# A change to a kernel

A Trainium2 kernel in raw Bass. Each change is traced through the code before it is run; then its result is given, and at the end why.

## The inputs

From the reference program:

~~~python
D_MODEL = 1024
BATCH = 1
SEQ = 256
DEPTH = 1
HEAD_DIM = 64
N_HEADS_A = 8
N_KV_A = 2
GQA_GROUP = N_HEADS_A // N_KV_A
N_HEADS_B = 8
WIDTH_A = N_HEADS_A * HEAD_DIM
WIDTH_B = N_HEADS_B * HEAD_DIM
KV_WIDTH_A = N_KV_A * HEAD_DIM
IN_WIDTH = WIDTH_A + 2 * KV_WIDTH_A + 3 * WIDTH_B
D_FF = 2816
CONV_WIDTH = 3
GRID_W = 64
ROPE_THETA = 10000.0
ROPE_AXIS_DIM = HEAD_DIM // 2
Q_BLOCK = 128
DIL_BLOCK = 64
DILATED_PATTERNS = ((128, 1), (512, 4), (2048, 16))
NORM_EPS = 1e-6
NEG_INF = -1e30
DEPTH_2 = 2
CTX_LEN = 256
ATT_HEADS = 8
ATT_HEAD_DIM = 64
ATT_QK_DIM = ATT_HEADS * 2 * ATT_HEAD_DIM
ATT_V_DIM = ATT_HEADS * 2 * ATT_HEAD_DIM
ROPE_BASE = 10000.0
ROPE_PAIRS = ATT_HEAD_DIM // 4
SSD_D_INNER = 2 * D_MODEL
SSD_HEAD_DIM = 64
SSD_HEADS = SSD_D_INNER // SSD_HEAD_DIM
SSD_GROUPS = 8
SSD_STATE = 128
SSD_CONV = 5
SSD_CHUNK = 128
SSD_CONV_DIM = SSD_D_INNER + 2 * SSD_GROUPS * SSD_STATE
D_FF_2 = 4 * D_MODEL
N_BRANCH = 2
N_MOD = 6
_drawn_inputs = setup_inputs
def setup_inputs(seed=0):
    out = dict(first_inputs(seed))
    for name, value in second_inputs(seed + 1).items():
        if name != "x":
            out[name + "_2"] = value
    return out
def setup_inputs(seed=0):
    import zlib
    import numpy as np
    out = dict(_drawn_inputs(seed))
    spreads = {}
    factors = {'conv_b': 4.52,
     'norm_mix_g_2': 4.553,
     'conv_b_2': 8.0,
     'ssd_d_2': 8.0,
     'ssd_norm_g_2': 7.683,
     'lambda_q1_2': 4.79,
     'lambda_k1_2': 8.0,
     'lambda_q2_2': 8.0,
     'lambda_k2_2': 8.0,
     'attn_subln_g_2': 8.0}
    for name, (base, spread) in spreads.items():
        noise = np.random.default_rng([zlib.crc32(name.encode()), seed]).standard_normal(out[name].shape)
        drawn = base * np.exp(spread * noise) if base else spread * noise
        out[name] = __import__('jax').numpy.asarray(drawn.astype(out[name].dtype))
    for name, factor in factors.items():
        out[name] = (out[name] * factor).astype(out[name].dtype)
    return out
~~~

## The kernel

This version passes the check below. Parts that the changes do not touch are left out, as marked.

~~~python
from contextlib import ExitStack, contextmanager
import numpy as np
import concourse.bass as bass
from concourse import mybir
F32 = mybir.dt.float32
F32R = mybir.dt.float32r
ALU = mybir.AluOpType
ACT = mybir.ActivationFunctionType
AX = mybir.AxisListType
P = 128
SEQ = 256
T = 2 * SEQ
D = 1024
KT = D // P
LT = SEQ // P
TT = T // P
HD = 64
HEADS = 8
D_FF = 2816
FFT = D_FF // P
# ... lines 21 to 25 left out
GW = GH * HD
# ... lines 27 to 30 left out
N_MOD = 48
SLOTS = 4
SLAB = 2048
# ... lines 34 to 36 left out
    ident = (i == j).astype(np.float32)
# ... lines 38 to 69 left out
    def skip(self, sem, k=1):
        self.n[sem.name] = self.n.get(sem.name, 0) + k
# ... lines 72 to 76 left out
    def made(self, sem, k=1):
        self.skip(sem, k)
        return sem, k
    def need(self, sem, k=1):
        self.skip(sem, k)
        return sem, self.value(sem)
# ... lines 83 to 85 left out
    def loop(self, times, per):
        with self.eng.Fori(0, times) as i:
            start = dict(self.n)
            self.i, self.per = i, {s.name: k for s, k in per}
            yield i
            for name, n in self.n.items():
                moved = n - start.get(name, 0)
                assert moved == self.per.get(name, 0), (name, moved)
            for name, k in self.per.items():
                self.n[name] = start.get(name, 0) + k * times
            self.i, self.per = None, {}
def two_blocks(nc, a, const, out):
    with ExitStack() as ctx:
# ... lines 99 to 102 left out
        PS = ctx.enter_context(nc.psum_tensor("PS", [P, 8, 512], F32))
        n_const = const.shape[1]
        K = sb("constants", [P, n_const])
# ... lines 106 to 120 left out
        R = ctx.enter_context(nc.sbuf_tensor("rounded", [P, n_work], F32R))
# ... lines 122 to 129 left out
        ident, heads, ones, turn1, turn2, t_gt, t_lt, t_le, t_ge = (
            K[:, n * P:(n + 1) * P] for n in range(9))
        at = 9 * P
# ... lines 133 to 136 left out
        by_cond = K[:, at + 2 * LT * SEQ:at + 2 * LT * SEQ + 2]
# ... lines 138 to 165 left out
        def dcol(name, j, i):
            return V[:, bass.ds(i + (rows[name] + j), 1)]
# ... lines 168 to 172 left out
        cact = sb("cact", [P, KT, 32])
        ctan = sb("ctan", [P, KT, 2])
        craw = sb("craw", [P, KT, 2])
        mod = sb("mod", [P, N_MOD, 2])
        mod_in = sb("mod_in", [P, N_MOD, 2])
# ... lines 178 to 182 left out
        stat = sb("stat", [P, 256])
# ... lines 184 to 192 left out
        slot_loaded = [sem(f"slot_loaded{s}") for s in range(SLOTS)]
        mod_ready = sem("mod_ready")
        mod_copied = sem("mod_copied")
        mod_turned = sem("mod_turned")
        mod_read = sem("mod_read")
        tile_ready = sem("tile_ready")
        act_freed = sem("act_freed")
        dve_freed = sem("dve_freed")
# ... lines 201 to 204 left out
        dve_step = sem("dve_step")
# ... lines 206 to 208 left out
        vec_ready, lam_sum, lam_exp, cond_tanh, cond_ready, mods_ready = map(
            sem, ("vec_ready", "lam_sum", "lam_exp", "cond_tanh", "cond_ready", "mods_ready"))
        head_sq, head_ms, head_rms, head_normed, rot_ready, rot_done = map(
            sem, ("head_sq", "head_ms", "head_rms", "head_normed", "rot_ready", "rot_done"))
        s_ready, max_ready, p_ready, a_ready, t_ready, at_ready, o_ready, o_done = map(
            sem, ("s_ready", "max_ready", "p_ready", "a_ready", "t_ready", "at_ready", "o_ready", "o_done"))
        y_summed, tok_rms, tok_scaled = map(sem, ("y_summed", "tok_rms", "tok_scaled"))
        conv_mid, taps_done, gate_act = map(sem, ("conv_mid", "taps_done", "gate_act"))
# ... lines 217 to 224 left out
        split_ready = sem("split_ready")
        round_ready = sem("round_ready")
# ... lines 227 to 232 left out
        slab_loaded, slab_freed, slab_used, first_slab = [], [], [], {}
# ... lines 234 to 245 left out
        w_in, w_out, w_up, w_down = (tiles(a[n]) for n in ("w_in", "w_out", "w_up", "w_down"))
        def of_layer(name, l):
            return tiles(a[name][l])
        def slot(s, kt, width):
            return ring[:, s, 0:kt * width].rearrange("p (k n) -> p k n", k=kt)
        raw1 = view(big1, 0, 14, SEQ)
# ... lines 252 to 255 left out
        mix1 = view(mid_a, 0, KT, SEQ)
        cv1 = view(big2, 0, 2, 2, SEQ)
# ... lines 258 to 261 left out
        mod_rows = rot2
        o2 = view(mid_o, 0, TT, D)
        prob = view(big2, 0, 2, 2 * T)
        amat = view(big2, 4 * T, 2, T)
        amatT = view(big2, 6 * T, 2, T)
        atmp = view(big2, 8 * T, 2, T)
# ... lines 268 to 278 left out
        def by_layer(name, tiles_n, at=0):
# ... lines 280 to 286 left out
        hm_hi = [view(R, AT["mid_v"], KT, T), view(R, AT["mid_v"], KT, SEQ)]
        hm_lo = view(R, AT["hT"], KT, T)
        ffn_hi, ffn_lo = view(R, AT["big1"], FFT, SEQ), view(R, AT["big2"] + 8 * SEQ, FFT, SEQ)
        up_at, up_rest_at, down_at = slabs_at("mid_o"), slabs_at("mid_a"), slabs_at("mid_a", "mid_o")
        hid_hi, hid_lo = ([view(R, AT[big], YT, T), view(R, AT[big], HIDT, SEQ)] for big in ("big1", "big2"))
        chan = [view(mid_o, 4 * T * n, 4, T) for n in range(2)]
        at = 9 * P
# ... lines 294 to 313 left out
        B_STATES = [3, 2, 1]
        HF = {3: 0, 0: 1, 1: 2}
        HB = {2: 3, 1: 4, 0: 5}
# ... lines 317 to 322 stand in the diff
            done = slab_freed
            loaded = [0] * SLOTS
            total = [0]
            def booked(freed_at, n=1, used_at=None):
                s = len(done) % SLOTS
                loaded[s] += 16 * n
                slab_loaded.append((slot_loaded[s], loaded[s]))
                done.append(freed_at)
                slab_used.append(used_at or freed_at)
            sp.dma_start(K[:, 0:3 * P], const[:, 0:3 * P]).then_inc(const_loaded, 16)
            sp.dma_start(xin[:, 0:LT, :], a["x"][0].rearrange("(t p) d -> p t d", p=P)).then_inc(x_loaded, 16)
            sp.dma_start(xin[:, LT:TT, :], a["ctx_2"][0].rearrange("(t p) d -> p t d", p=P)).then_inc(x_loaded, 16)
            sp.wait_ge(vec_loaded, 16 * (len(pieces) + 8))
            sp.dma_start(K[:, 3 * P:], const[:, 3 * P:]).then_inc(tables_loaded, 16)
            mods = [0]
            def freed(slab):
                if slab >= SLOTS:
                    sp.wait_ge(*done[slab - SLOTS])
            def load(parts, tiles_after):
                s = len(done) % SLOTS
                freed(len(done))
                for dst, src in parts(s):
                    sp.dma_start(dst, src).then_inc(slot_loaded[s], 16)
                booked((tile_ready, total[0] + tiles_after), len(parts(s)))
            def load_mods(ada):
                s = len(done) % SLOTS
                freed(len(done))
                j = mods[0] % (N_MOD // 2)
                sp.dma_start(slot(s, KT, 256), ada[:, :, j * 256:(j + 1) * 256]).then_inc(slot_loaded[s], 16)
                mods[0] += 1
                booked((mod_ready, mods[0]))
            def slabs(n, kt, width, src, tiles_done, body=SLOTS, parts=None):
                parts = parts or (lambda s, j: [(slot(s, kt, width), src(j))])
                turns = n // body
# ... lines 357 to 359 left out
                if turns >= 3:
                    slope = tiles_done(2 * body) - tiles_done(body)
                    s0 = len(done) - body
                    with sp.Fori(1, turns) as i:
                        for q in range(body):
                            s = (s0 + q) % SLOTS
                            sp.wait_ge(tile_ready, i * slope + (total[0] + tiles_done(body + q - SLOTS + 1) - slope))
                            for dst, part in parts(s, i * body + q):
                                sp.dma_start(dst, part).then_inc(slot_loaded[s], 16)
                    for j in range(body, body * turns):
                        booked((tile_ready, total[0] + tiles_done(j + 1)), len(parts(0, 0)))
# ... lines 371 to 377 stand in the diff
                            s = (s0 + 2 * q + m) % SLOTS
                            wait(q, m)
                            if m == 0:
                                for dst, src in parts(s, j + q):
                                    sp.dma_start(dst, src).then_inc(slot_loaded[s], 16)
                            else:
                                sp.dma_start(slot(s, KT, 256), ada[:, :, bass.ds(j * 256 + (m0 + q) * 256, 256)])\
                                    .then_inc(slot_loaded[s], 16)
                s0, m0 = len(done), mods[0] % (N_MOD // 2)
# ... lines 387 to 398 stand in the diff
            def wide(w, c0, n, per=2):
                slabs(n, KT, 256, lambda j: w[:, :, bass.ds(j * 256 + c0, 256)], lambda j: per * j)
            wide(w_in, 0, 2)
            slabs(1, KT, 256, None, lambda j: 2 * j, parts=lambda s, j: [
                (slot(s, KT, 256)[:, :, n * HD:(n + 1) * HD], w_in[:, :, 512 + HD * (n // 2):576 + HD * (n // 2)])
# ... lines 404 to 417 stand in the diff
                slabs(2, halves, P, lambda j: w_down[:, halves * j:halves * (j + 1), n * P:(n + 1) * P],
                      lambda j: (j + 1) // 2)
            for l in range(LAYERS):
                wi = of_layer("w_in_2", l)
                first_slab["q", l] = len(done)
# ... lines 423 to 444 left out
                with sp.Fori(1, GROUPS) as g:
                    for q in range(4):
                        s = (s0 + q) % SLOTS
                        sp.wait_ge(tile_ready, g * per_group + (total[0] + after[q] - per_group))
# ... lines 449 to 461 left out
                if l == 0:
                    ada = of_layer("ada_w_2", l + 1)
# ... lines 464 to 483 left out
        def _(pe):
# ... lines 485 to 490 left out
            def ring_wait(sem):
                _, v = c.need(sem)
# ... lines 493 to 498 left out
            def bodies(n, body, work, per):
                turns = n // body
# ... lines 501 to 508 left out
                        work(j, 0)
            def weights(k=16):
                s = slab[0] % SLOTS
                slab[0] += 1
# ... lines 513 to 518 stand in the diff
                for k in range(KT):
                    g = slice(32 * (k % 4), 32 * (k % 4) + 32)
                    mm = pe.matmul(PS[g, b, 0:256], cact[:, k, :], w[:, k, :], start=(k < 4), stop=(k >= 4))
                mm.then_inc(*c.made(mod_ready))
                n = mods[0] % (N_MOD // 2)
                mods[0] += 1
                if n or c.i is not None:
                    mod_columns(n - 1)
            def mod_columns(n):
                pe.wait_ge(*c.need(mod_copied))
                if n > 0:
                    pe.wait_ge(*c.need(mod_read))
                for m in range(2):
                    mm = pe.matmul(PS[:, 7, 2 * m:2 * m + 2], mod_rows[:, n % 2, m * P:(m + 1) * P], by_cond,
                                   start=True, stop=True)
                mm.then_inc(*c.made(mod_turned))
            def mods_end():
                mod_columns(N_MOD // 2 - 1)
                c.skip(mod_read)
            splits = [0]
            def split_weights(hi_at, lo_at, kt, width, k):
                s, n = slab[0] % SLOTS, splits[0]
                slab[0] += 1
                splits[0] += 1
                c.skip(slot_loaded[s], k)
# ... lines 544 to 550 stand in the diff
                def work(j, i):
                    if rest:
                        w_hi, w_lo = split_weights(hi_at, lo_at, kt, width, 16 * loads)
                        passes = [(w_hi, rhs), (w_hi, rest), (w_lo, rhs)]
                    else:
                        passes = [(slot(weights(16 * loads), kt, width), rhs)]
                    half = j % halves
                    for m in range(per_slab):
                        b = tile[0] % 4
                        if half == 0:
                            ring_wait(freed)
                        for k in range(kt):
                            for n_pass, (w, x) in enumerate(passes):
                                mm = pe.matmul(PS[:, b, 0:cols], w[:, k, m * P:(m + 1) * P], x(half * kt + k),
                                               start=(half == 0 and k == 0 and n_pass == 0),
                                               stop=(half == halves - 1 and k == kt - 1 and n_pass == len(passes) - 1))
                        if half == halves - 1:
# ... lines 568 to 574 stand in the diff
                    kinds += [loads] + [1] * (j in with_mods)
                n_mods = len(kinds) - body
                assert len(kinds) % SLOTS == 0 or n // body < 2
                per = [(slot_loaded[(s0 + q) % SLOTS], 16 * sum(kinds[q::SLOTS])) for q in range(SLOTS)]
                per += [(tile_ready, moved), (freed, moved), (mod_ready, n_mods)]
                per += [(q, n_mods) for q in (mod_copied, mod_turned, mod_read)]
                bodies(n, body, work, per + [(split_ready, body)] * (rest is not None))
                if n // body >= 2:
                    mods[0] += n_mods * (n // body - 1)
                ring_end(freed)
            def to_tokens(n, width, n_tok, freed, parts=None, hi_at=None):
                ring_begin(freed)
                def work(j, i):
# ... lines 588 to 592 left out
                    for t in range(n_tok):
                        b = tile[0] % 4
                        ring_wait(freed)
                        for k in range(KT):
                            for n_pass, (x, w) in enumerate(passes):
                                mm = pe.matmul(PS[:, b, 0:width], x[:, k, t * P:(t + 1) * P], w[:, k, :],
                                               start=(k == 0 and n_pass == 0),
                                               stop=(k == KT - 1 and n_pass == len(passes) - 1))
                        mm.then_inc(*c.made(tile_ready))
# ... lines 602 to 605 left out
            def norm(cols):
                for k in range(KT):
                    pe.wait_ge(*c.need(squares))
                    mm = pe.matmul(PS[:, 4, 0:cols], ones, hT[:, k, 0:cols], start=(k == 0), stop=(k == KT - 1))
# ... lines 610 to 614 left out
            def turn(parts):
# ... lines 616 to 618 left out
                for n, src in enumerate(parts):
                    mm = pe.transpose(PS[0:src.shape[1], b, n * P:n * P + src.shape[0]], src,
# ... lines 621 to 651 left out
            for n in range(3):
                pe.matmul(PS[:, 4 + n, :], turn1, raw1[:, 2 * n:2 * n + 2, :], start=True, stop=True).then_inc(*c.made(rot_ready))
# ... lines 654 to 656 left out
                head_squares(n)
            to_tokens(1, 256, LT, act_freed)
            c.skip(head_rms, 4)
            def scores1(u):
# ... lines 661 to 681 stand in the diff
                if u == n_u - 1:
                    pe.wait_ge(*c.need(at_ready))
                if u >= 1:
                    pe.wait_ge(*c.need(o_done))
                for e in range(2):
                    h = 2 * hp + e
                    v0 = HD * (h // 4) if kind == "A" else P + HD * h
                    for t in range(LT):
                        mm = pe.matmul(PS[:, 7, e * HD:(e + 1) * HD],
                                       amatT[:, u % 2, (e * LT + t) * P:(e * LT + t + 1) * P],
# ... lines 692 to 724 stand in the diff
            stage()
            for l in range(LAYERS):
                norm(T)
                pe.wait_ge(*c.need(shifted, 2 * KT))
# ... lines 729 to 736 left out
                for n in range(2 * KT):
                    src = qT[l] if n < KT else kT
# ... lines 739 to 746 left out
                def scores2(u):
                    h, q = units[u]
                    k0, nk = (0, T) if q < LT else (SEQ, SEQ)
                    if u >= 3:
                        pe.wait_ge(*c.need(p_ready, 2))
                    for e in range(2):
                        r = slice(e * HD, (e + 1) * HD)
                        mm = pe.matmul(PS[:, 2 * (u % 3) + e, 0:nk], qT[l][r, h, q * P:(q + 1) * P], kT[r, h, k0:k0 + nk],
                                       start=True, stop=True)
                    mm.then_inc(*c.made(s_ready))
                def outputs2(u):
# ... lines 758 to 763 left out
                    for n in range(nt):
                        mm = pe.matmul(PS[:, 7, 0:P], amatT[:, u % 2, n * P:(n + 1) * P],
                                       v2[:, k0 + n, h * P:(h + 1) * P], start=(n == 0), stop=(n == nt - 1))
                    mm.then_inc(*c.made(o_ready))
                n_u = len(units)
# ... lines 769 to 785 left out
                to_features(4, lambda k: att_hi[l][:, k, :], q_cols, dve_freed, rest=lambda k: att_lo[l][:, k, :],
                            hi_at=mix_at[l])
# ... lines 788 to 790 left out
                for t in range(TT):
                    for m, lhs, r0, n in ((0, t_gt, 0, 32), (32, t_le, 0, 32), (64, t_lt, 32, 32), (96, t_ge, 32, 32),
                                          (128, ones, 0, 64)):
                        mm = pe.matmul(PS[:, t, m:m + n], lhs, dta[:, t, r0:r0 + n], start=True, stop=True)
# ... lines 795 to 802 left out
                def product(n):
# ... lines 804 to 813 left out
                    if n < 4:
                        m = P if n == 3 else 0
                        for k in range(KT):
                            for w, x in ((w_hi, hs_hi), (w_hi, hs_lo), (w_lo, hs_hi)):
                                mm = pe.matmul(PS[:, b, :], w[:, k, m:m + P], x[:, k, :], start=(k == 0 and x is hs_hi and w is w_hi),
                                               stop=(k == KT - 1 and w is w_lo))
                    else:
                        for t in range(2):
                            t0 = (2 * (n - 4) + t) * P
                            for k in range(KT):
                                for w, x in ((w_hi, hs_hi), (w_hi, hs_lo), (w_lo, hs_hi)):
                                    mm = pe.matmul(PS[:, b, t * GW:(t + 1) * GW], x[:, k, t0:t0 + P], w[:, k, :],
# ... lines 826 to 952 left out
        def _(act):
# ... lines 954 to 984 left out
            def round_slab(slabs, n, at, size=SLAB):
                if n >= len(slabs):
                    return
                act.wait_ge(*slab_loaded[slabs[n]])
                if n >= len(at):
                    act.wait_ge(*slab_used[slabs[n - len(at)]])
                round_part(n, at, slabs[n], size)
# ... lines 992 to 1019 left out
            def unload_head(j):
                b = tile[0] % 4
                tile[0] += 1
                act.wait_ge(*c.need(tile_ready))
                act.activation(sq1[:, j, :], PS[:, b, 0:SEQ], ACT.Square).then_inc(*c.made(head_sq))
                act.activation(raw1[:, j, :], PS[:, b, 0:SEQ], ACT.Copy).then_inc(*c.made(act_freed))
            def head_roots(n):
                act.wait_ge(*c.need(head_ms))
                act.activation(sq1[:, 2 * n:2 * n + 2, :], PS[:, 4 + n % 4, :].rearrange("p (a b) -> p a b", a=2), ACT.Sqrt,
                               scale=1.0 / HD, bias=eps[:, 0:1]).then_inc(*c.made(head_rms))
# ... lines 1030 to 1042 left out
            for t in range(LT):
                unload(v1[:, t:t + 1, P + 256:P + 512], 256)
            def exp1(u):
                act.wait_ge(*c.need(max_ready))
# ... lines 1047 to 1053 stand in the diff
                        ins.then_inc(*c.made(p_ready))
            def weightsT(u, n):
                act.wait_ge(*c.need(t_ready))
                if u >= 2:
                    act.wait_ge(*c.need(o_ready))
                act.activation(amatT[:, u % 2, 0:n], PS[:, 6, 0:n], ACT.Copy).then_inc(*c.made(at_ready))
            n_u = len(UNITS1)
# ... lines 1061 to 1067 left out
            act.wait_ge(*c.need(o_done, n_u))
            for t in range(LT):
                for e in range(2):
                    act.activation(junk[:, 0:512], o1[:, t, e * 512:(e + 1) * 512], ACT.Square,
                                   accum_out=stat[:, 128 + 2 * t + e:129 + 2 * t + e]).then_inc(*c.made(act_step))
                    act.wait_ge(*c.sofar(act_step))
            act.activation(stat[:, 136:140], stat[:, 128:132], ACT.Sqrt, scale=1.0 / 512, bias=eps[:, 0:1])\
                .then_inc(*c.made(tok_rms))
            c.skip(tok_scaled, 2 * LT)
            for f in range(KT):
                turned_to(mix1[:, f, :], SEQ, col("outa_norm_g", f) if f < 4 else col("outb_norm_g", f - 4))
# ... lines 1079 to 1085 stand in the diff
                act.wait_ge(*c.need(scaled))
                act.activation(hm_hi[1][:, k, :], hT[:, k, 0:SEQ], ACT.Copy).then_inc(*c.made(hi_ready))
            round_slab(ups, 1, up_at)
            c.skip(lo_ready, KT)
            c.skip(dve_freed, KT)
            tile0 = tile[0]
            def taps(j, at, ahead=None):
# ... lines 1093 to 1117 stand in the diff
            tile[0] += 2 * FFT
            passed(KT)
            c.skip(dve_freed, 2 * FFT + KT)
            stage()
            for l in range(LAYERS):
# ... lines 1123 to 1132 left out
                for k in range(KT):
                    for e in range(2):
                        act.wait_ge(*c.need(scaled))
                        h = hT[:, k, e * SEQ:(e + 1) * SEQ]
                        act.activation(h, h, ACT.Identity, bias=mod[:, k, e:e + 1]).then_inc(*c.made(shifted))
# ... lines 1138 to 1180 left out
                n_u = len(units)
# ... lines 1182 to 1390 left out
        def _(dve):
# ... lines 1392 to 1397 left out
            def settle(sem=None):
                dve.wait_ge(*c.sofar(sem or dve_step))
            def step(ins):
                return ins.then_inc(*c.made(dve_step))
# ... lines 1402 to 1417 left out
            def next_tile():
                b = tile[0] % 4
                tile[0] += 1
                dve.wait_ge(*c.need(tile_ready))
# ... lines 1422 to 1432 left out
            mods = [0]
            def copy_mods(j):
                n = mods[0] % (N_MOD // 2)
                mods[0] += 1
                dve.wait_ge(*c.need(mod_ready))
# ... lines 1438 to 1443 stand in the diff
                    .then_inc(*c.made(mod_read))
            dve.memset(eps[:, :], EPS).then_inc(*c.made(vec_ready))
            dve.wait_ge(small_loaded, 16 * 9 * LAYERS)
# ... lines 1447 to 1470 left out
            dve.tensor_scalar(cact[:, :, 0:2], craw[:, :, :], 0.5, None, ALU.mult).then_inc(*c.made(cond_ready))
# ... lines 1472 to 1491 left out
            for n in range(3):
                dve.wait_ge(*c.need(rot_ready))
                t2 = rot1[:, n, :].rearrange("p (a b) -> p a b", a=2)
                src = raw1[:, 2 * n:2 * n + 2, :]
# ... lines 1496 to 1498 left out
                dve.tensor_tensor(src, src, t2, ALU.add).then_inc(*c.made(rot_done))
            for n in range(3, 7):
                norm_heads(n)
            n_u = len(UNITS1)
            def max1(u):
# ... lines 1504 to 1517 stand in the diff
            def weights1(u):
                kind, hp, q = UNITS1[u]
                dve.wait_ge(*c.need(p_ready))
                if u >= 2:
                    dve.wait_ge(*c.need(t_ready))
                src = prob[:, u % 2, 0:T]
# ... lines 1524 to 1531 stand in the diff
                        ins = dve.scalar_tensor_tensor(out=dst[:, r], in0=src[:, r], scalar=1.0, in1=times_seen[q],
                                                       op0=ALU.mult, op1=ALU.mult, accum_out=rs[:, e:e + 1])
                        if e:
                            ins.then_inc(*c.made(a_ready))
                    settle(a_ready)
                    step(dve.reciprocal(stat[:, 160 + 2 * u:162 + 2 * u], rs))
            def out1(u):
                kind, hp, q = UNITS1[u]
                dve.wait_ge(*c.need(o_ready))
                c0 = (0 if kind == "A" else 512) + 2 * hp * HD
                dve.tensor_tensor(o1[:, q, c0:c0 + 2 * HD].rearrange("p (a b) -> p a b", a=2),
# ... lines 1543 to 1554 stand in the diff
            step(dve.reciprocal(stat[:, 144:148], stat[:, 136:140]))
            settle()
            settle(o_done)
            for t in range(LT):
                for e in range(2):
                    h = o1[:, t, e * 512:(e + 1) * 512]
                    dve.tensor_scalar(h, h, stat[:, 144 + 2 * t + e:145 + 2 * t + e], None, ALU.mult).then_inc(*c.made(tok_scaled))
# ... lines 1562 to 1576 stand in the diff
                        dve.wait_ge(*c.need(conv_mid))
                        c.skip(tile_ready)
                        cv = cv1[:, j, e, :]
                        step(dve.scalar_tensor_tensor(out=cv[:, 1:SEQ], in0=PS[:, b, 0:SEQ - 1],
                                                      scalar=dcol("conv_w", 22 * e + j, i * 2), in1=cv[:, 1:SEQ],
                                                      op0=ALU.mult, op1=ALU.add))
                        settle()
                        dve.scalar_tensor_tensor(out=cv[:, 0:SEQ - 1], in0=PS[:, b, 1:SEQ],
                                                 scalar=dcol("conv_w", 88 + 22 * e + j, i * 2), in1=cv[:, 0:SEQ - 1],
                                                 op0=ALU.mult, op1=ALU.add).then_inc(*c.made(taps_done))
                    dve.wait_ge(*c.need(gate_act))
                    settle(taps_done)
                    n = bass.ds(i * 2 + j, 1)
                    bg, bv = ((tile0 + 2 * j + e) % 4 for e in range(2))
                    step(dve.tensor_tensor(ffn_hi[:, n, :], PS[:, bg:bg + 1, 0:SEQ], cv1[:, j, 1:2, :], ALU.mult))
                    dve.tensor_tensor(PS[:, bv, 0:SEQ], PS[:, bg, 0:SEQ], cv1[:, j, 1, :], ALU.mult).then_inc(*c.made(dve_freed))
                    settle()
# ... lines 1594 to 1602 stand in the diff
                dve.tensor_tensor(xT[:, k, 0:SEQ], xT[:, k, 0:SEQ], PS[:, b, 0:SEQ], ALU.add).then_inc(*c.made(dve_freed))
            stage()
            for l in range(LAYERS):
# ... lines 1606 to 1616 left out
                dve.tensor_scalar(hgate[:, :, :], mod[:, 16:24, :], 0.5, None, ALU.mult).then_inc(*c.made(mods_ready))
# ... lines 1618 to 1622 left out
                for n in range(2 * KT):
# ... lines 1624 to 1630 left out
                    dve.tensor_tensor(h, h, rot2[:, n % 2, :], ALU.add).then_inc(*c.made(rot_done))
                passed(16 + 8)
                units = units2(l)
                n_u = len(units)
# ... lines 1635 to 1723 left out
                def taps(g, p, j):
                    st, off = (2, j) if j < 2 else (1, 16 + 8 * (j - 2))
                    u = PS[:, j % 3, :].rearrange("p (s t) -> p s t", s=2)
                    cv = chan[p][:, j, :].rearrange("p (s t) -> p s t", s=2)
                    dve.wait_ge(*c.need(conv_mid))
                    c.skip(tile_ready)
                    for n, d in enumerate((-2, -1, 1, 2)):
                        to, fr = slice(max(0, -d), SEQ - max(0, d)), slice(max(0, d), SEQ - max(0, -d))
                        ins = dve.scalar_tensor_tensor(out=cv[:, :, to], in0=u[:, :, fr],
                                                       scalar=V[:, bass.ds(g * st + (cw + 32 * (d + 2) + off), 1)],
                                                       in1=cv[:, :, to], op0=ALU.mult, op1=ALU.add)
                        if n < 3:
                            step(ins)
                            settle()
                        else:
                            ins.then_inc(*c.made(dve_freed))
# ... lines 1740 to 1755 left out
                def weights(g, t):
                    lo = dt_lo[:, :, :]
                    step(dve.tensor_tensor(lo, bc_mid(cb_lo[:, t, :], GH), heads_of(dt, t, 0, g, P), ALU.mult))
                    dve.wait_ge(*c.need(dtu_ready))
                    settle()
                    step(dve.tensor_tensor(per_head(dt_up[:, t % 2, :]), lo, per_head(dt_up[:, t % 2, :]), ALU.add))
                    dve.wait_ge(*c.need(e_ready))
                    settle()
                    dve.tensor_tensor(ex[:, t % 2, :], dt_up[:, t % 2, :], ex[:, t % 2, :], ALU.mult).then_inc(*c.made(m_ready))
# ... lines 1765 to 1919 left out
        def _(pool):
# ... lines 1921 to 1939 left out
            def rests(slabs, at, body=SLOTS, size=SLAB, lo_at=None):
                with c.loop(len(slabs) // body, [(round_ready, body), (split_ready, body)]):
                    for q in range(body):
                        s = slabs[q] % SLOTS
                        pool.wait_ge(*c.need(round_ready))
                        lo = lo_at[q] if lo_at else AT["ring"] + s * SLAB
                        pool.tensor_tensor(view(R, lo, size), ring[:, s, 0:size],
                                           view(R, at[q % len(at)], size), ALU.subtract).then_inc(*c.made(split_ready))
            def split(slabs, hi_at):
                def one(q, i, slope, free_slope):
                    s, n = slabs[q] % SLOTS, len(split_slabs)
                    loaded, at = slab_loaded[slabs[q]]
                    pool.wait_ge(loaded, i * slope + at)
                    if n >= 2:
                        freed, at = slab_used[split_slabs[n - 2]]
                        pool.wait_ge(freed, i * free_slope + at)
# ... lines 1956 to 1958 left out
                    pool.tensor_tensor(lo, raw, hi, ALU.subtract).then_inc(*c.made(split_ready))
                    split_slabs.append(slabs[q])
                body, turns = 4, len(slabs) // 4
                for q in range(body):
                    one(q, 0, 0, 0)
                if turns >= 2:
                    moved = [(slab_loaded[slabs[q + body]][1] - slab_loaded[slabs[q]][1],
                              slab_used[slabs[q + body]][1] - slab_used[slabs[q]][1]) for q in range(body)]
                    with c.loop(turns - 1, [(pool_step, body), (split_ready, body)]) as i:
                        for q in range(body):
                            one(body + q, i, *moved[q])
# ... lines 1970 to 1976 stand in the diff
            for l in range(LAYERS):
                ny = len(y_chunks(l))
                if l == 0:
                    s0 = first_slab["q", l]
# ... lines 1981 to 1991 left out
                def rest_of_group(q):
                    s, words = (s0 + q) % SLOTS, SLAB // 2 if q < 2 else SLAB
                    pool.wait_ge(*c.need(round_ready))
                    pool.tensor_tensor(view(R, AT["ring"] + s * SLAB, words), ring[:, s, 0:words],
                                       view(R, group_hi(s, q), words), ALU.subtract).then_inc(*c.made(split_ready))
# ... lines 1997 to 2100 left out
~~~

## The check

Each version is built for the chip and then run in the instruction-level simulator with its race detector on. The run must end, and the outputs must be finite and agree with the reference within bounds. A version can fail by a data race, a semaphore race, a deadlock, NaN or inf, wrong values, a read of memory that it has not written, or a refusal by the build. The simulator fills memory that was never written with NaN and refuses most reads of bytes that still belong to an earlier tile. The race detector takes semaphore waits and drains, with what follows from them, as order. Queue order serves between TensorE's matmuls and transposes, except in the row-tile case below; on another engine it does not order a compute instruction's write after an earlier compute instruction's read, whatever the distance. It also counts as data races, when nothing orders them, two engines on one PSUM bank and 32-partition quadrant, reads included; two matmuls from different row tiles of one tiling mode into one bank and quadrant; and two Pool instructions in which different Q7 cores both read or both write the same 16 partitions, the cores being counted from each operand's start partition. A wait on an engine's compute instruction covers its earlier compute instructions. Most reads of SBUF or PSUM bytes last written under another tensor's name are refused, padding included.

## Change 1, to the kernel above

~~~diff
--- before.py
+++ after.py
@@ -317,6 +317,10 @@
         def units2(l):
             return [(h, q) for h in range(HEADS) for q in range(TT if l == 0 else LT)]
         UNITS1 = [(kind, hp, q) for kind in "AB" for hp in range(4) for q in range(LT)]
+        def rows_bank(n):
+            return 4 if n < len(UNITS1) else 6
+        def columns_bank(n):
+            return 5 if n + 2 < len(UNITS1) else 7
         @block.sync
         def _(sp):
             c = Counts(sp)
@@ -371,7 +375,15 @@
                     for j in range(body * turns, n):
                         load(lambda s: parts(s, j), tiles_done(j + 1))
                 total[0] += tiles_done(n)
-            def slabs_and_mods(n, parts, ada, copied=False):
+            def load_copied(n, parts):
+                for j in range(n):
+                    s = len(done) % SLOTS
+                    freed(len(done))
+                    for dst, src in parts(s, j):
+                        sp.dma_start(dst, src).then_inc(slot_loaded[s], 16)
+                    booked((split_ready, j + 1), len(parts(s, j)), (tile_ready, total[0] + 2 * (j + 1)))
+                total[0] += 2 * n
+            def slabs_and_mods(n, parts, ada):
                 def turn(j, i, wait):
                     for q in range(2):
                         for m in range(2):
@@ -387,12 +399,11 @@
                 turn(0, 0, lambda q, m: freed(s0 + 2 * q + m))
                 with sp.Fori(1, n // 2) as i:
                     turn(i * 2, i, lambda q, m:
-                         sp.wait_ge(split_ready, i * 2 + (q - 1)) if m == 0 and copied else
                          sp.wait_ge(tile_ready, i * 4 + (total[0] + 2 * q - 2)) if m == 0 else
                          sp.wait_ge(mod_ready, i * 2 + (mods[0] + q - 1)))
                 for j in range(n):
                     used = (tile_ready, total[0] + 2 * (j + 1))
-                    booked((split_ready, j + 1) if copied else used, len(parts(0, 0)), used)
+                    booked(used, len(parts(0, 0)), used)
                     mods[0] += 1
                     booked((mod_ready, mods[0]))
                 total[0] += 2 * n
@@ -404,14 +415,18 @@
                 for n in range(4)])
             slabs(1, KT, 128, lambda j: w_in[:, :, 640:768], lambda j: 2 * j)
             wide(w_in, 768, 6)
-            wide(w_out, 0, 4)
             ada = of_layer("ada_w_2", 0)
-            for _ in range(2):
+            for _ in range(len(UNITS1)):
+                load_mods(ada)
+            for j in range(4):
+                wide(w_out, j * 256, 1)
+                load_mods(ada)
+            for _ in range(4):
                 load_mods(ada)
             first_slab["up"] = len(done)
-            slabs_and_mods(FFT, lambda s, j: [
-                (slot(s, KT, 256)[:, :, 0:P], w_up[:, :, bass.ds(j * P, P)]),
-                (slot(s, KT, 256)[:, :, P:2 * P], w_up[:, :, bass.ds(j * P + D_FF, P)])], ada, copied=True)
+            load_copied(FFT, lambda s, j: [
+                (slot(s, KT, 256)[:, :, 0:P], w_up[:, :, j * P:(j + 1) * P]),
+                (slot(s, KT, 256)[:, :, P:2 * P], w_up[:, :, j * P + D_FF:(j + 1) * P + D_FF])])
             halves = FFT // 2
             first_slab["down"] = len(done)
             for n in range(KT):
@@ -513,6 +528,32 @@
                 pe.wait_ge(*c.need(slot_loaded[s], k))
                 return s
             mods = [0]
+            def early_mod():
+                n = mods[0]
+                mods[0] += 1
+                w = slot(weights(), KT, 256)
+                if n >= 1:
+                    pe.wait_ge(mod_copied, n)
+                for k in range(KT):
+                    g = slice(32 * (k % 4), 32 * (k % 4) + 32)
+                    mm = pe.matmul(PS[g, rows_bank(n), 0:256], cact[:, k, :], w[:, k, :],
+                                   start=(k < 4), stop=(k >= 4))
+                mm.then_inc(*c.made(mod_ready))
+                if n >= 2:
+                    early_columns(n - 2)
+            def early_columns(n):
+                pe.wait_ge(mod_copied, n + 1)
+                if n > 0:
+                    pe.wait_ge(mod_read, n)
+                for m in range(2):
+                    mm = pe.matmul(PS[:, columns_bank(n), 2 * m:2 * m + 2], mod_rows[:, n % 2, m * P:(m + 1) * P], by_cond,
+                                   start=True, stop=True)
+                mm.then_inc(*c.made(mod_turned))
+            def early_mods_end():
+                for n in range(N_MOD // 2 - 2, N_MOD // 2):
+                    early_columns(n)
+                c.skip(mod_copied, N_MOD // 2)
+                c.skip(mod_read, N_MOD // 2)
             def mod_slab():
                 w = slot(weights(), KT, 256)
                 b = 5 + mods[0] % 2
@@ -544,7 +585,7 @@
                 pe.wait_ge(*c.need(split_ready))
                 return part_of_slab(hi_at, n, kt, width), part_of_slab(lo_at, n, kt, width) if lo_at else lo_slab(s, kt, width)
             def to_features(n, rhs, cols, freed, kt=KT, width=256, halves=1, loads=1, body=None, with_mods=(),
-                            rest=None, hi_at=None, lo_at=None):
+                            mod=None, rest=None, hi_at=None, lo_at=None):
                 ring_begin(freed)
                 per_slab = width // P
                 body = body or SLOTS * halves
@@ -568,7 +609,7 @@
                             mm.then_inc(*c.made(tile_ready))
                             tile[0] += 1
                     if j in with_mods:
-                        mod_slab()
+                        (mod or mod_slab)()
                 moved = body * per_slab // halves
                 s0, kinds = slab[0], []
                 for j in range(body):
@@ -661,21 +702,25 @@
                 kind, hp, q = UNITS1[u]
                 if u == UNITS1.index(("B", 0, 0)):
                     pe.wait_ge(*c.need(head_normed, 8))
-                if u >= 3:
+                if u >= 2:
                     pe.wait_ge(*c.need(p_ready))
                 for e in range(2):
                     r = slice(e * HD, (e + 1) * HD)
                     tq = hp if kind == "A" else 6 + hp
                     tk = 4 + hp // 2 if kind == "A" else 10 + hp
-                    mm = pe.matmul(PS[:, 2 * (u % 3) + e, 0:SEQ], raw1[r, tq, q * P:(q + 1) * P], raw1[r, tk, :],
+                    mm = pe.matmul(PS[:, 2 * (u % 2) + e, 0:SEQ], raw1[r, tq, q * P:(q + 1) * P], raw1[r, tk, :],
                                    start=True, stop=True)
                 mm.then_inc(*c.made(s_ready))
-            def turn_weights(u, n):
-                pe.wait_ge(*c.need(a_ready))
+            def turn_weights(u, n, src=None):
+                if src is None:
+                    src = amat[:, u % 2, :]
+                    pe.wait_ge(*c.need(a_ready))
+                else:
+                    c.skip(a_ready)
                 if u >= 1:
                     pe.wait_ge(*c.need(at_ready))
                 for m in range(n):
-                    mm = pe.transpose(PS[:, 6, m * P:(m + 1) * P], amat[:, u % 2, m * P:(m + 1) * P], ident)
+                    mm = pe.transpose(PS[:, 6, m * P:(m + 1) * P], src[:, m * P:(m + 1) * P], ident)
                 mm.then_inc(*c.made(t_ready))
             def outputs1(u):
                 kind, hp, q = UNITS1[u]
@@ -692,33 +737,37 @@
                                        v1[:, t, v0:v0 + HD], start=(t == 0), stop=(t == LT - 1))
                 mm.then_inc(*c.made(o_ready))
             n_u = len(UNITS1)
+            pe.wait_ge(*c.need(cond_ready))
             scores1(0)
             scores1(1)
             for u in range(n_u + 1):
                 if u + 2 < n_u:
                     scores1(u + 2)
                 if u < n_u:
-                    turn_weights(u, 4)
+                    turn_weights(u, 4, prob[:, u % 2, 0:T] if UNITS1[u][0] == "A" else None)
                 if u >= 1:
                     outputs1(u - 1)
-            c.skip(p_ready, 3)
+                if u < n_u:
+                    early_mod()
+            c.skip(p_ready, 2)
             pe.wait_ge(*c.need(o_done))
             pe.wait_ge(*c.need(tok_scaled, 2 * LT))
             turn_begin()
             for f in range(KT):
                 turn([o1[:, t, f * P:(f + 1) * P] for t in range(LT)])
             turn_end()
-            to_features(4, lambda k: mix1[:, k, :], SEQ, dve_freed)
+            to_features(4, lambda k: mix1[:, k, :], SEQ, dve_freed, with_mods=range(4), mod=early_mod)
             stage()
+            for _ in range(2):
+                early_mod()
             norm(SEQ)
-            pe.wait_ge(*c.need(cond_ready))
             for _ in range(2):
-                mod_slab()
+                early_mod()
+            early_mods_end()
             pe.wait_ge(*c.need(lo_ready, KT))
             c.skip(scaled, KT)
-            to_features(FFT, lambda k: hm_hi[1][:, k, :], SEQ, dve_freed, loads=2, body=2, with_mods=(0, 1),
+            to_features(FFT, lambda k: hm_hi[1][:, k, :], SEQ, dve_freed, loads=2,
                         rest=lambda k: hm_lo[:, k, 0:SEQ], hi_at=up_at, lo_at=up_rest_at)
-            mods_end()
             splits[0] = 0
             to_features(2 * KT, lambda k: ffn_hi[:, k, :], SEQ, dve_freed, kt=FFT // 2, width=P, halves=2,
                         rest=lambda k: ffn_lo[:, k, :], hi_at=down_at)
@@ -1047,7 +1096,7 @@
                 if u >= 2:
                     act.wait_ge(*c.need(a_ready))
                 for e in range(2):
-                    src = PS[:, 2 * (u % 3) + e, 0:SEQ] if UNITS1[u][0] == "A" else atmp[:, u % 2, e * SEQ:(e + 1) * SEQ]
+                    src = PS[:, 2 * (u % 2) + e, 0:SEQ] if UNITS1[u][0] == "A" else atmp[:, u % 2, e * SEQ:(e + 1) * SEQ]
                     ins = act.activation(prob[:, u % 2, e * SEQ:(e + 1) * SEQ], src, ACT.Exp,
                                          bias=stat[:, 2 * u + e:2 * u + e + 1], accum_out=stat[:, 64 + 2 * u + e:65 + 2 * u + e])
                     if e:
@@ -1079,7 +1128,7 @@
             passed(KT)
             stage()
             norm(SEQ)
-            ups = range(first_slab["up"], first_slab["up"] + 2 * FFT, 2)
+            ups = range(first_slab["up"], first_slab["up"] + FFT)
             downs = range(first_slab["down"], first_slab["down"] + 2 * KT)
             round_slab(ups, 0, up_at)
             for k in range(KT):
@@ -1093,25 +1142,27 @@
                 for e in range(2):
                     b = (tile0 + 2 * j + e) % 4
                     act.wait_ge(*c.need(tile_ready))
-                    act.activation(cv1[:, j, e, :], PS[:, b, 0:SEQ], ACT.Identity, scale=dcol("conv_w", 44 + 22 * e + j, at),
+                    act.activation(cv1[:, j % 2, e, :], PS[:, b, 0:SEQ], ACT.Identity, scale=dcol("conv_w", 44 + 22 * e + j, at),
                                    bias=dcol("conv_b", 22 * e + j, at)).then_inc(*c.made(conv_mid))
                 if ahead:
                     ahead()
                 act.wait_ge(*c.need(taps_done))
                 c.skip(taps_done)
-                act.activation(PS[:, (tile0 + 2 * j) % 4, 0:SEQ], cv1[:, j, 0, :], ACT.Gelu_apprx_tanh).then_inc(*c.made(gate_act))
+                act.activation(PS[:, (tile0 + 2 * j) % 4, 0:SEQ], cv1[:, j % 2, 0, :], ACT.Gelu_apprx_tanh).then_inc(*c.made(gate_act))
             for j in range(2):
                 taps(j, 0, lambda: round_slab(ups, 2 + j, up_at))
-            turns = FFT // 2 - 2
-            with c.loop(turns, [(tile_ready, 4), (conv_mid, 4), (taps_done, 4), (gate_act, 2), (round_ready, 2)]) as i:
+            turns = FFT // 4 - 1
+            with c.loop(turns, [(tile_ready, 8), (conv_mid, 8), (taps_done, 8), (gate_act, 4), (round_ready, 4)]) as i:
                 def round_later(j):
-                    (loaded, now), (_, later) = (slab_loaded[ups[4 + j + n]] for n in (0, 2))
+                    (loaded, now), (_, later) = (slab_loaded[ups[4 + j + n]] for n in (0, 4))
                     act.wait_ge(loaded, i * (later - now) + now)
                     round_part(j, up_at, ups[4 + j])
-                for j in range(2):
-                    taps(j, i * 2 + 2, lambda: round_later(j))
+                for j in range(4):
+                    taps(j, i * 4 + 2, lambda: round_later(j))
             for j in range(2):
-                taps(j, 2 * turns + 2)
+                taps(j, 4 * turns + 2, lambda: round_slab(ups, 4 * turns + 4 + j, up_at))
+            for j in range(2):
+                taps(j, 4 * turns + 4)
             down_words = FFT // 2 * P
             for n in range(len(downs)):
                 round_slab(downs, n, down_at, down_words)
@@ -1438,6 +1489,15 @@
                 dve.tensor_copy(mod_rows[:, n % 2, :], PS[:, 5 + n % 2, 0:256]).then_inc(*c.made(mod_copied))
                 if n or c.i is not None:
                     copy_columns(j - 1)
+            def early_rows(n):
+                if n >= 2:
+                    early_columns(n - 2)
+                dve.wait_ge(*c.need(mod_ready))
+                dve.tensor_copy(mod_rows[:, n % 2, :], PS[:, rows_bank(n), 0:256]).then_inc(*c.made(mod_copied))
+            def early_columns(n):
+                dve.wait_ge(*c.need(mod_turned))
+                dve.tensor_copy(mod_in[:, 2 * n:2 * n + 2, :], PS[:, columns_bank(n), 0:4].rearrange("p (m e) -> p m e", e=2))\
+                    .then_inc(*c.made(mod_read))
             def copy_columns(j):
                 dve.wait_ge(*c.need(mod_turned))
                 dve.tensor_copy(mod_in[:, bass.ds(j * 2, 2), :], PS[:, 7, 0:4].rearrange("p (m e) -> p m e", e=2))\
@@ -1504,14 +1564,14 @@
                 kind, hp, q = UNITS1[u]
                 dve.wait_ge(*c.need(s_ready))
                 if kind == "A":
-                    src = PS[:, 2 * (u % 3):2 * (u % 3) + 2, 0:SEQ]
+                    src = PS[:, 2 * (u % 2):2 * (u % 2) + 2, 0:SEQ]
                 else:
                     for e in range(2):
                         slope = 2.0 ** -(2 * hp + e + 1)
                         if u - 2 >= 8 and e == 0:
                             dve.wait_ge(p_ready, u - 1)
                         step(dve.scalar_tensor_tensor(out=atmp[:, u % 2, e * SEQ:(e + 1) * SEQ], in0=far[q], scalar=slope,
-                                                      in1=PS[:, 2 * (u % 3) + e, 0:SEQ], op0=ALU.mult, op1=ALU.add))
+                                                      in1=PS[:, 2 * (u % 2) + e, 0:SEQ], op0=ALU.mult, op1=ALU.add))
                     settle()
                     src = atmp[:, u % 2, :].rearrange("p (a b) -> p a b", a=2)
                 dve.tensor_reduce(stat[:, 2 * u:2 * u + 2], src, AX.X, ALU.max, negate=True).then_inc(*c.made(max_ready))
@@ -1524,8 +1584,7 @@
                 dst = amat[:, u % 2, :]
                 rs = stat[:, 64 + 2 * u:66 + 2 * u]
                 if kind == "A":
-                    step(dve.reciprocal(stat[:, 160 + 2 * u:162 + 2 * u], rs))
-                    dve.tensor_copy(dst, src).then_inc(*c.made(a_ready))
+                    dve.reciprocal(stat[:, 160 + 2 * u:162 + 2 * u], rs).then_inc(*c.made(a_ready))
                 else:
                     for e in range(2):
                         r = slice(e * SEQ, (e + 1) * SEQ)
@@ -1543,12 +1602,14 @@
                                   PS[:, 7, 0:2 * HD].rearrange("p (a b) -> p a b", a=2),
                                   bc(stat[:, 160 + 2 * u:162 + 2 * u], HD), ALU.mult).then_inc(*c.made(o_done))
             for u in range(n_u + 2):
+                if u < n_u:
+                    max1(u)
                 if 1 <= u <= n_u:
                     weights1(u - 1)
-                if u < n_u:
-                    max1(u)
                 if u >= 2:
+                    early_rows(u - 2)
                     settle()
+                    settle(a_ready)
                     out1(u - 2)
             c.skip(t_ready, 2)
             dve.wait_ge(*c.need(tok_rms))
@@ -1562,15 +1623,21 @@
             for k in range(KT):
                 b = next_tile()
                 dve.tensor_tensor(xT[:, k, 0:SEQ], xT[:, k, 0:SEQ], PS[:, b, 0:SEQ], ALU.add).then_inc(*c.made(dve_freed))
+                if k % 2:
+                    early_rows(n_u + k // 2)
             stage()
+            for n in range(2):
+                early_rows(n_u + 4 + n)
             norm(lambda k, e: col("norm2_g", k), SEQ)
-            for j in range(2):
-                copy_mods(j)
+            for n in range(2):
+                early_rows(n_u + 6 + n)
+            for n in range(2):
+                early_columns(n_u + 6 + n)
             for k in range(KT):
                 rest_of(hm_lo[:, k, 0:SEQ], hT[:, k, 0:SEQ], hm_hi[1][:, k, :])
             tile0 = tile[0]
-            with c.loop(FFT // 2, [(tile_ready, 4), (conv_mid, 4), (dve_step, 6), (taps_done, 4), (dve_freed, 4), (gate_act, 2),
-                                   (mod_ready, 2), (mod_copied, 2), (mod_turned, 2), (mod_read, 2)]) as i:
+            with c.loop(FFT // 2, [(tile_ready, 4), (conv_mid, 4), (dve_step, 6), (taps_done, 4), (dve_freed, 4),
+                                   (gate_act, 2)]) as i:
                 for j in range(2):
                     for e in range(2):
                         b = (tile0 + 2 * j + e) % 4
@@ -1594,9 +1661,7 @@
                     settle(dve_freed)
                     dve.tensor_tensor(ffn_lo[:, n, :], PS[:, bv:bv + 1, 0:SEQ], ffn_hi[:, n, :], ALU.subtract)\
                         .then_inc(*c.made(dve_freed))
-                    copy_mods(i * 2 + (2 + j))
             mods[0] = N_MOD // 2
-            copy_columns(N_MOD // 2 - 1)
             tile[0] += 2 * FFT
             for k in range(KT):
                 b = next_tile()
@@ -1970,7 +2035,9 @@
                     split_slabs.extend(slabs[2 * body:])
             stage()
             stage()
-            rests(range(first_slab["up"], first_slab["up"] + 2 * FFT, 2), up_at, body=2, lo_at=up_rest_at)
+            s0 = first_slab["up"]
+            rests(range(s0, s0 + 20), up_at, lo_at=2 * up_rest_at)
+            rests(range(s0 + 20, s0 + FFT), up_at, body=2, lo_at=up_rest_at)
             rests(range(first_slab["down"], first_slab["down"] + 2 * KT), down_at, size=FFT // 2 * P)
             stage()
             c.skip(o_done, len(UNITS1))
~~~

### Trace

1. The diff, in order.
- `rows_bank` is 4 for n<16, then 6. `columns_bank` is 5 for n<14, then 7.
- `load_copied` gives 22 unrolled up slabs, booked on `split_ready`. `slabs_and_mods` loses `copied`.
- SP order: 16 ada slabs, four pairs (w_out, ada), 4 ada, 22 up.
- PE gains `early_mod`, `early_columns`, `early_mods_end` and the `mod` argument.
- `scores1` uses 2 bank pairs instead of 3. A units are transposed straight from `prob`.
- The up projection has body 4 and no mods.
- ACT: banks `u % 2`, `ups` with step 1, taps by four.
- DVE: `early_rows`/`early_columns`, `max1` before `weights1`, no copy for A, no mods in the FFN loop.
- Pool: `rests` on 20 slabs with body 4, then 2.

2. Slab order. w_in takes 2+1+1+6=10 slabs. Ada slabs are 10..25, pairs 26..33, ada 34..37, up 38..59, down 60..75. PE takes 16 `early_mod`, then per j one w_out and one mod (`with_mods=range(4)`), then 2, then 2: 24 mods in the same order. Ada slab 14 waits done[10]=(mod_ready,1). w_out slab 26 waits done[22]=(mod_ready,13). Up slab 38 waits (mod_ready,21), and PE makes that without any up slab. No cycle comes from the ring.

3. w_out bookkeeping. Each `wide(w_out, j*256, 1)` adds 2 to `total[0]`, 8 in all, as before. In `to_features` the kinds number 8, which passes `% SLOTS`, and n//body is 1, so `early_mod` sees a plain Python count.

4. Rows bank. Does PE overwrite bank 4 before DVE read it? `pe.wait_ge(mod_copied, n)` before mod n covers rows 0..n-1. First use, n=0: banks 4..6 held the rope results (DVE) and head squares (ACT `head_roots`). PE passed `scores1(2)`, which needs p_ready 1. That `Exp` is later on ACT than the head roots it follows and depends on DVE's `max1(0)`, which stands after the rope and `norm_heads`. Earlier readers are covered.

5. Switch at n=16 to bank 6. Its last reader is ACT's `turned_to`, after the `turn` calls on `o1`; `turn_end()` waits `turned_freed` for it. The norm then writes bank 4, last read by `turned_to` too; mod 16 waited mod_copied 16. Closed.

6. Columns bank. Columns 0..13 use bank 5, columns 14.. use bank 7. Columns 14 is issued in mod 16, after `pe.wait_ge(*c.need(o_done))`, whose count is 15+1=16, so `out1(15)` has left bank 7. Columns n waits mod_read n, which is columns n-1 read. The row matmuls accumulate k and k+4 per quadrant: `start=(k<4)` clears only that quadrant, which agrees with what the Trainium skill states of the zero region on PSUM.

7. DVE side of `mod_rows`. Rows n overwrites the half of n-2. `early_rows(n)` first runs `early_columns(n-2)`, waiting mod_turned, which is the PE read of rows n-2. Calls: n=0..15 in the unit loop, 16..19 at k=1,3,5,7, then 20,21, then 22,23; columns 22,23 close the list. All 48 columns of `mod_in` are written. PE's `early_mods_end` needs copied 24 and read 23, both reachable. The counts skipped are 24 and 24, equal to the old total.

8. Does `mod_rows = rot2` share bytes with `prob`, `amat` or `o1`, now that it is live during attention? The defining line is left out; nothing printed shows an overlap, and the question stays open as a risk.

9. Deadlock over the unit loop, middle u=8. DVE `max1(8)` needs `scores1(8)`, PE iteration 6, which needs p_ready 7 (unit 6), whose maximum is long done. PE must first pass iteration 5: `turn_weights(5)`, `outputs1(4)` (o_done of unit 3, DVE iteration 5), mod 5 (mod_copied 5, rows 4 at DVE iteration 6). All precede. DVE `early_rows(6)` needs mod 6 in PE iteration 6, after `outputs1(5)` (o_done of unit 4, DVE iteration 6). `out1(6)` needs PE iteration 7, with `turn_weights(7)`. Unit 15: rows 15 at u=17 needs mod 15 of PE iteration 15. Progress holds; first trips have fewer waits.

10. A units from `prob`. Is prob complete when PE transposes? `scores1(u+2)` waits p_ready u+1 just before `turn_weights(u)`; this holds for u=0..7. Is it overwritten too soon? `exp1(u+2)` now gets from a_ready only DVE's reciprocal, not the PE read. The order can come from ACT's `weightsT(u)` waiting `t_ready` before `exp1(u+2)`. The ACT loop is left out. PE and DVE demand that `weightsT(u)` comes before `exp1(u+3)`; the usual exp(u), weightsT(u-1) order would close this, but it is not visible.

11. Score banks. `scores1(u+2)` writes over bank pair u%2 after p_ready of unit u. For A that covers ACT's read and, through max_ready, DVE's; for B DVE's read into `atmp` precedes max_ready. PE needs 14 plus skip 2 =16. `atmp` reuse keeps `dve.wait_ge(p_ready, u - 1)`.

12. `out1(u-2)` reads the A reciprocal of stat: `settle(a_ready)` is there. For B, `settle()` covers it. `cond_ready` is now awaited before any `cact` read.

13. Up slabs. Slab n is freed at split_ready n+1; PE reads copies (`hi_at`, `lo_at`), ACT's rounding precedes Pool's subtraction through round_ready. Pool: 5 trips of 4, then 1 of 2 =22; slots (38+q)%4 repeat, parity of the copies is kept by `2*up_rest_at` if that list has two entries, which the former body-2 use fits.

14. Copy reuse. Rounding n overwrites copy n%2, last read by slab n-2. In `taps` both tile_ready waits of slab n-2 come before `ahead()`. ACT: 2 taps (rounding 2,3), 4 trips of 4 (rounding 4..19), 2 (rounding 20,21), 2 =22. `at` is 0, 4i+2, 18, 20. Counts 8,8,8,4,4 match the declared per-trip values. `round_later` slope is over slabs 4 apart in one slot, 32 each. `cv1[:, j % 2]` matches DVE's two-wide j.

15. PE up loop: body 4 over 22: 5 turns and a remainder of 2. The loop lines of `bodies`, which must serve the remainder, are left out. Banks advance 8 per trip (0 mod 4), splits by 4, slots by 4: remainder slots, copies and banks line up. DVE makes one dve_freed per tile, 44.

16. Down copies enter mid_a and mid_o after `taps` awaited all 44 tiles. Later `mod_slab` starts at mods 24, equal to 0 mod 24, on both engines.

17. Weighing. No counter, bank or ring slot is found broken. The riskiest access is `exp1(u+2)` writing the `prob` half that PE transposes, closed by `act.wait_ge(*c.need(t_ready))` in `weightsT(u)` under the usual ACT order; the second is the placement of `rot2`. The forecast is a pass, with those two hidden lines as the remaining doubt.

Verdict before the run: it passes the check (chance of passing: 75 in 100).

### Result

The version passed the check. It also gave the right result on a Trainium2 chip.

## Why change 1 passed

A near version failed with a data race:

~~~text
PsumBankConflict: PSUM bank conflict (core 0): DVE READ(PS) and the earlier PE WRITE(PS) both use PSUM bank 5, partitions 0-31, and nothing orders them: the earlier instruction is PE instruction #250 and engine DVE is only synchronized with PE instructions through #245.
Prior Instruction I-1077 :  PE Matmult out=[dt.float32@PS_set+2816:[[4096, 32], [1, 256]]] in=[dt.float32@ring_set+7168:[[8192, 128], [1, 256]], dt.float32@cact_set+128:[[256, 128], [1, 32]]] start_tensor_calc=False stop_tensor_calc=True tile_size=(128, 32) tile_position=(0, 0) 
[cut]
~~~

From that version to this one (the hunks that bear on the fault; 2 others are left out):

~~~diff
--- before.py
+++ after.py
@@ -318,4 +318,8 @@
             return [(h, q) for h in range(HEADS) for q in range(TT if l == 0 else LT)]
         UNITS1 = [(kind, hp, q) for kind in "AB" for hp in range(4) for q in range(LT)]
+        def rows_bank(n):
+            return 4 if n < len(UNITS1) else 6
+        def columns_bank(n):
+            return 5 if n + 2 < len(UNITS1) else 7
         @block.sync
         def _(sp):
@@ -529,9 +533,9 @@
                 mods[0] += 1
                 w = slot(weights(), KT, 256)
-                if n >= 2:
-                    pe.wait_ge(mod_copied, n - 1)
+                if n >= 1:
+                    pe.wait_ge(mod_copied, n)
                 for k in range(KT):
                     g = slice(32 * (k % 4), 32 * (k % 4) + 32)
-                    mm = pe.matmul(PS[g, 5, 256 * (n % 2):256 * (n % 2) + 256], cact[:, k, :], w[:, k, :],
+                    mm = pe.matmul(PS[g, rows_bank(n), 0:256], cact[:, k, :], w[:, k, :],
                                    start=(k < 4), stop=(k >= 4))
                 mm.then_inc(*c.made(mod_ready))
@@ -543,5 +547,5 @@
                     pe.wait_ge(mod_read, n)
                 for m in range(2):
-                    mm = pe.matmul(PS[:, 7, 256 + 2 * m:258 + 2 * m], mod_rows[:, n % 2, m * P:(m + 1) * P], by_cond,
+                    mm = pe.matmul(PS[:, columns_bank(n), 2 * m:2 * m + 2], mod_rows[:, n % 2, m * P:(m + 1) * P], by_cond,
                                    start=True, stop=True)
                 mm.then_inc(*c.made(mod_turned))
@@ -1490,8 +1494,8 @@
                     early_columns(n - 2)
                 dve.wait_ge(*c.need(mod_ready))
-                dve.tensor_copy(mod_rows[:, n % 2, :], PS[:, 5, 256 * (n % 2):256 * (n % 2) + 256]).then_inc(*c.made(mod_copied))
+                dve.tensor_copy(mod_rows[:, n % 2, :], PS[:, rows_bank(n), 0:256]).then_inc(*c.made(mod_copied))
             def early_columns(n):
                 dve.wait_ge(*c.need(mod_turned))
-                dve.tensor_copy(mod_in[:, 2 * n:2 * n + 2, :], PS[:, 7, 256:260].rearrange("p (m e) -> p m e", e=2))\
+                dve.tensor_copy(mod_in[:, 2 * n:2 * n + 2, :], PS[:, columns_bank(n), 0:4].rearrange("p (m e) -> p m e", e=2))\
                     .then_inc(*c.made(mod_read))
             def copy_columns(j):
~~~

In this version the PSUM row buffer of the early mods is handed over strictly. PE `early_mod` n runs `pe.wait_ge(mod_copied, n)` before writing `PS[g, rows_bank(n), 0:256]`. DVE copies rows n only after `mod_ready`, and PE cannot start mod n+1 until that copy has counted.

The near version split bank 5 into halves and waited only for `mod_copied` n-1. While DVE copied rows n-1 from one half, PE could write rows n into the other. The message fits: its PE write starts at 2816 = 5*512 + 256, the half used for odd n. DVE was synchronized only through PE #245, and the write is #250. The message does not print the DVE address, so a copy of the even half is likely. Disjoint columns do not help: the rule, in the message and in the Trainium skill's account of PSUM, goes by bank and 32-partition quadrant.

The columns moved too. They had shared bank 7 with `outputs1` and `out1`. `columns_bank` now gives bank 5 for n below 14. Columns 14, in bank 7, are issued in mod 16, after `pe.wait_ge(*c.need(o_done))` has reached 16. No run shows that bank 7 sharing failing by itself.

The trace in hindsight. Steps 4 to 6 decided it: `pe.wait_ge(mod_copied, n)` covers rows 0..n-1, bank 6 is taken after `turn_end()`, and bank 7 after `o_done` 16 and the same `turn_end()`. The closing step ranked `prob` and `rot2` above the shared PSUM banks, where the near version broke. Step 10 rested on the left-out ACT loop and its usual order, step 8 on the unseen `rot2` bytes, step 13 on the length of `up_rest_at`, step 15 on the unseen body of `bodies`. The pass settles these four doubts for the simulator; the chip run adds only a right result there.

To carry over. When work on PE and DVE is interleaved through one PSUM bank, check that the wait before each PE write covers DVE's last read of any column of that bank and quadrant, not just of the half being overwritten.
